# A change to a kernel

A Trainium2 kernel in raw Bass. Each change is traced through the code before it is run; then its result is given, and at the end why.

## The inputs

From the reference program:

~~~python
D_MODEL = 1024
BATCH = 1
SEQ = 512
DEPTH = 1
N_META = 16
ATT_HEADS = 4
ATT_HEAD_DIM = 64
ATT_V_DIM = 2 * ATT_HEAD_DIM
REC_HEADS = 4
REC_DK = 128
REC_DV = 128
ATT_WIDTH = ATT_HEADS * ATT_V_DIM
REC_WIDTH = REC_HEADS * REC_DV
MIX_WIDTH = ATT_WIDTH + REC_WIDTH
COL_SIZES = (
    ATT_HEADS * 2 * ATT_HEAD_DIM,
    ATT_HEADS * 2 * ATT_HEAD_DIM,
    ATT_WIDTH,
    REC_HEADS * REC_DK,
    REC_HEADS * REC_DK,
    REC_WIDTH,
    REC_WIDTH,
)
IN_COLS = sum(COL_SIZES)
SPLIT_POINTS = tuple(int(v) for v in np.cumsum(COL_SIZES)[:-1])
Q_BLOCK = 128
REC_CHUNK = 64
ROPE_THETA = 10000.0
PEER_HEADS = 8
PEER_QUERY_DIM = 256
N_KEYS = 128
N_EXPERTS = N_KEYS * N_KEYS
PEER_TOPK = 16
PEER_BLOCK = 128
EPS = 1e-6
DEPTH_2 = 4
N_MIXERS = 3
EXPAND = 2
D_INNER = EXPAND * D_MODEL
POOL_WINDOWS = (2, 4, 8, 16)
N_POOL_GROUPS = len(POOL_WINDOWS)
POOL_GROUP = D_INNER // N_POOL_GROUPS
CONV_WIDTH = 3
N_HEADS = 16
QK_NOPE_DIM = 128
QK_ROPE_DIM = 64
Q_LORA_RANK = 384
def setup_inputs(seed=0):
    out = dict(first_inputs(seed))
    for name, value in second_inputs(seed + 1).items():
        if name != "x":
            out[name + "_2"] = value
    return out
def setup_inputs(seed=0):
    import zlib
    import numpy as np
    out = dict(_drawn_inputs(seed))
    spreads = {}
    factors = {'diff_lambda_k2': 4.173,
     'pool_norm_2': 2.777,
     'pool_scale_2': 3.941,
     'conv_norm_2': 2.79,
     'mla_norm_2': 8.0,
     'mla_q_norm_2': 8.0,
     'mla_kv_norm_2': 8.0,
     'final_norm_2': 2.795}
    for name, (base, spread) in spreads.items():
        noise = np.random.default_rng([zlib.crc32(name.encode()), seed]).standard_normal(out[name].shape)
        drawn = base * np.exp(spread * noise) if base else spread * noise
        out[name] = __import__('jax').numpy.asarray(drawn.astype(out[name].dtype))
    for name, factor in factors.items():
        out[name] = (out[name] * factor).astype(out[name].dtype)
    return out
~~~

## The kernel

This version passes the check below. Parts that the changes do not touch are left out, as marked.

~~~python
import math
from contextlib import ExitStack
import numpy as np
import concourse.bass as bass
from concourse import mybir
F32 = mybir.dt.float32
F32R = mybir.dt.float32r
BF16 = mybir.dt.bfloat16
PARTS = 3
BATCH = 8
I32 = mybir.dt.int32
U32 = mybir.dt.uint32
# ... lines 13 to 15 left out
P = 128
D = 1024
KD = D // P
T = 512
TT = T // P
M = 16
TM = T + M
TH = T // 2
EPS = 1e-6
# ... lines 25 to 33 left out
KI = DI // P
WINDOWS = (2, 4, 8, 16)
MLA_HEADS = 16
QL, KL = 3, 2
MLA_SCALE = (128 + 64) ** -0.5
COLUMNS = 53200
STAGE = 64
# ... lines 41 to 44 left out
RING = 4
SLAB = 8 * P
# ... lines 47 to 56 left out
SLAB_AT, N_FIRST = _starts(_FIRST, 0)
# ... lines 58 to 68 left out
        for slab in range(start, start + size):
# ... lines 70 to 77 left out
TILE_AT, N_TILES = _starts(
    (("ak", 4), ("aq", 4), ("rf", 4), ("av", 5), ("rq", 4), ("ri", 5), ("rg", 4), ("wo", 8), ("wq", 16), ("sk", 16),
     ("hid", KEYS), ("pin0", 32), ("pgrp0", 16), ("pout0", 8), ("cin", 64), ("cout", 8),
     ("mlat", 6), ("mz", 16), ("mqr", 8), ("mhead", 48), ("mout", 8),
     ("pin1", 32), ("pgrp1", 16), ("pout1", 8)), 0)
# ... lines 83 to 99 left out
def _weight_places(tile):
# ... lines 101 to 103 left out
    first = (QL + KL) * i + (QL if x == "k" else 0)
    return [("w", w // 8, w % 8) for w in range(first, first + (QL if x == "q" else KL))]
def _head_slabs():
    order, last = [], {}
# ... lines 108 to 116 left out
    out, step = {}, 0
    for x in range(RING, len(HEAD_SLABS) + RING):
        step = max(step + 1 if x > RING else 0, step_of.get(HEAD_SLAB_LAST[x - RING], -1) + 1)
# ... lines 120 to 127 left out
    for step, products in at_step.items():
# ... lines 129 to 132 left out
OUT_ORDER, OUT_AT_STEP = _out_order()
# ... lines 134 to 137 left out
        s0, t0 = SLAB_AT[name], TILE_AT[name]
# ... lines 139 to 167 left out
NORMS = (("mix", 8), ("ffn", 8), ("fin1", 0), ("pool0", 8), ("conv", 8), ("mla", 8), ("qlat", 3), ("kvlat", 2), ("pool1", 8), ("fin2", 8))
NORM_I = {name: i for i, (name, _) in enumerate(NORMS)}
NORM_K = dict(NORMS)
NORM_AT, _ = _starts(NORMS, 0)
STREAMED = ("ffn", "pool0", "conv", "mla", "pool1", "fin2")
AHEAD_OF_NORM = ("mix", "ffn", "pool0", "conv", "mla", "pool1")
RAW_AT, _ = _starts([(name, KD) for name in AHEAD_OF_NORM], 0)
RAW_TILES = dict(mix=4, ffn=6, pool0=4, conv=4, mla=6, pool1=4)
SCALED_AT, _ = _starts([(name, RAW_TILES[name]) for name in AHEAD_OF_NORM], 0)
FIRST_OF = dict(mix="ak", ffn="wq", pool0="pin0", conv="cin", mla="mlat", pool1="pin1")
SPLIT_AT, _ = _starts([(name, n) for name, n in NORMS if name in ("mix", "ffn", "pool0", "conv", "mla", "qlat", "kvlat", "pool1")], 0)
# ... lines 179 to 186 left out
def product(pe, out, w, x, start, stop):
    pe.matmul(out, w[1], x[0], start=start, stop=False)
    pe.matmul(out, w[0], x[1], start=False, stop=False)
    return pe.matmul(out, w[0], x[0], start=False, stop=stop)
# ... lines 191 to 197 left out
    def wait(self, n=None):
        self.eng.wait_ge(self.sem, at(self.n if n is None else n, self.i, self.per))
# ... lines 200 to 205 left out
def build(nc, a):
    with ExitStack() as ctx:
        psA = ctx.enter_context(nc.psum_tensor("ring_banks", [P, 4, 512], F32))
        psB = ctx.enter_context(nc.psum_tensor("work_banks", [P, 4, 512], F32))
# ... lines 210 to 225 left out
        def sem(name):
            return ctx.enter_context(nc.semaphore(name))
        hT = region("hT", KD, T)
        xn = region("xn", KD, T)
        spare = region("spare", KD * T)
        xx = rounded("xx", "xn", 2 * KD, T)
# ... lines 232 to 238 left out
        sq = region("sq", 2, TM)
# ... lines 240 to 242 left out
        newt = region("newt", TM)
        token_ms, token_root = [region(f"token_{x}", 2, TT) for x in ("mean", "root")]
        token_rstd = region("token_factor", 2, TT)
        ones = region("ones", P)
        const = region("const", N_CONST)
        par = region("par", N_PAR)
        ident = const[:, 0:P]
# ... lines 250 to 252 left out
        def pcol(name, i=0, n=1):
            c = PAR_AT[name] + i
            return par[:, c:c + n]
# ... lines 256 to 355 left out
        zb_lo = rounded("zb_lo", "zb", KI, T)
# ... lines 357 to 389 left out
        def raw_parts(name, *columns):
            parts = [nc.alloc_sbuf_tensor_at(f"raw_{name}{i}", [P, n, T], F32R, offset=base + 4 * column)[:]
# ... lines 392 to 404 left out
        raw_x = dict(
# ... lines 406 to 408 left out
            conv=raw_parts("conv", (place["y_lo"], KD), (place["y_hi"], KD)),
# ... lines 410 to 437 left out
        z_h = sem("gated_split")
# ... lines 439 to 441 left out
        done = sem("tile_computed")
        out_ = sem("tile_taken")
        sqr = sem("square_ready")
        squ = sem("square_summed")
        tot = sem("streamed_squares_summed")
        n_f = sem("token_factor_ready")
        n_sp = sem("token_factor_spread")
        msr = sem("mean_square_ready")
        roots_in = sem("root_table_in")
        rtr = sem("root_ready")
        xnr = sem("normed_ready")
# ... lines 453 to 530 left out
        s_out = sem("output_written")
        block = ctx.enter_context(nc.Block())
        def slab(s):
            return whi[s % RING], wlo[s % RING]
# ... lines 535 to 540 left out
        def pick(parts, *index):
            return tuple(p[(slice(None),) + index] for p in parts)
        def slab_n(s):
            return s + 1 - 2 * (s > SLAB_AT["sk"])
        def slab_in(eng, s, i=None, per=RING):
            eng.wait_ge(split_v_ if s in VECTOR_SLABS else split, at(LOW_N[s], i, per))
        @block.sync
        def _(sp):
            def load_slab(src, s, j, i=None):
                if s >= RING:
                    step = 0 if i is None else FREED[s] - FREED[s - RING]
                    sp.wait_ge(done, at(FREED[s - RING], i, step))
                piece = src[j] if i is None else src[bass.ds(i * RING + j, 1)].rearrange("o p n -> p (o n)")
                sp.dma_start(slot[s % RING], piece.rearrange("p (k m) -> p k m", k=8)).then_inc(loaded[s % RING], 16)
            def layer(name, n, first=True):
# ... lines 556 to 562 left out
                if name == "mout":
                    for x in range(RING, n):
                        last, k = OUT_ORDER[8 * (x - RING) + 7]
                        if k == 15:
                            sp.wait_ge(done, TILE_AT["mout"] + last + 1)
# ... lines 568 to 581 left out
            for k in range(KD):
                sp.dma_start(hT[:, k, :], a["xT"][:, k, :]).then_inc(s_x[k], 16)
# ... lines 584 to 589 left out
            for name, n in _FIRST[1:]:
                layer(name, n)
                if name == "aq":
                    sp.wait_ge(done, TILE_AT["ak"] + 4)
# ... lines 594 to 603 left out
            def next_u(u, i=None):
                s = U_AT + RING + u
                if u < KEYS - RING:
                    sp.wait_ge(done, at(FREED[s - RING], i, 4))
# ... lines 608 to 618 left out
            last = T // STAGE - 1
            for t in range(T // STAGE):
# ... lines 621 to 626 left out
                if t == last:
                    sp.wait_ge(p_gw[0], (last + 1) // 2 * PIECES * 16)
# ... lines 629 to 632 left out
            sp.wait_ge(p_gw[1], last // 2 * PIECES * 16)
            sp.wait_ge(p_st, STAGE // 4 * (last + 1))
            write_gates(last, 0, p_g0)
# ... lines 636 to 645 left out
            write_gates(last, 1, p_gw[1])
            sp.wait_ge(p_g0, 16)
            group(0, 0, None)
            for u in range(KEYS - TAIL, KEYS):
                next_u(u)
                write_gates(last, u - KEYS + TAIL + 2, p_gw[1])
            for c in range(TAIL + 2, PIECES):
                write_gates(last, c, p_gw[1])
            sp.wait_ge(p_gw[1], last // 2 * PIECES * 16 + (PIECES - 1) * 16)
# ... lines 655 to 657 left out
            with sp.Fori(0, 15) as i:
                for b in range(2):
                    group(2 + b, b, i)
            for s in range(SLAB_AT["pin0"], SLAB_AT["pin0"] + RING):
                load_slab(a["w2"], s, s - N_FIRST - KEYS)
            sp.wait_ge(p_yd, 1)
            sp.dma_start(rcnt, a["counts"]).then_inc(s_tab2, 16)
            for name, n in _SECOND:
                layer(name, n, first=name != "pin0")
# ... lines 667 to 676 stand in the diff
            pool.wait_ge(s_ones, 1)
            def split_slab(s, i=None):
                pool.wait_ge(whr, at(slab_n(s), i, RING))
                w_hi, w_lo = slab(s)
                pool.tensor_tensor(w_lo, slot[s % RING], w_hi.bitcast(F32), ALU.subtract).then_inc(split, 1)
            def split_slabs(s0, n):
                with pool.Fori(0, n // RING) as i:
                    for r in range(RING):
                        split_slab(s0 + r, i)
# ... lines 686 to 712 left out
        def _(pe):
            def norm(name, meta=False):
                n, k0, kn = NORM_I[name], NORM_AT[name], NORM_K[name]
                if n:
                    pe.wait_ge(msr, NORM_I["fin1"] if name == "pool0" else n)
                if name in STREAMED:
                    pe.wait_ge(squ, k0 + kn)
                    for c in range(TT):
                        mm = pe.matmul(psB[:, 3, c:c + 1], newt[:, c * P:(c + 1) * P], ones[:, 0:1], start=True, stop=True)
                    mm.then_inc(tot, 1)
                    return
                for k in range(kn):
                    pe.wait_ge(sqr, k0 + k + 1)
                    if meta:
                        pe.matmul(psB[:, 2, 0:M], ones, sq[:, (k0 + k) % 2, T:TM], start=(k == 0), stop=(k == kn - 1))
                    pe.matmul(psB[:, 3, :], ones, sq[:, (k0 + k) % 2, 0:T],
                              start=(k == 0), stop=(k == kn - 1)).then_inc(squ, 1)
            def spread_tokens(name):
                pe.wait_ge(n_f, STREAMED.index(name) + 1)
                for x in range(2 if name == "pool0" else 1):
                    for c in range(TT):
                        factor = token_rstd[:, x, c:c + 1].to_broadcast([P, P])
                        mm = pe.matmul(psB[:, 2 - x, c * P:(c + 1) * P], factor, ident, start=True, stop=True)
                mm.then_inc(n_sp, 1)
            def sum_heads(first, bank):
                for h in range(HEADS):
                    pe.wait_ge(h_sq, first + h + 1)
# ... lines 740 to 743 left out
            def spread_factor(h, bank):
                for c in range(TT):
                    factor = head_factor[:, h, c:c + 1].to_broadcast([P, P])
                    mm = pe.matmul(psB[:, bank, c * P:(c + 1) * P], factor, ident, start=True, stop=True)
                mm.then_inc(h_sp, 1)
            def free_bank(t, i=None, per=0):
                if t >= RING:
                    pe.wait_ge(out_, at(t - RING + 1, i, per))
                return psA[:, t % RING, :]
            def both_sums(k):
                x = NORM_AT["pool0"] + k
                if k == 0:
                    pe.wait_ge(p_ya, HEADS + 1)
                    pe.wait_ge(msr, NORM_I["fin1"])
                pe.wait_ge(sqr, x + 1)
# ... lines 759 to 761 left out
                mm.then_inc(squ, 1)
            def first_tiles(name):
                s0, t0 = SLAB_AT[FIRST_OF[name]], TILE_AT[FIRST_OF[name]]
                for r in range(RAW_TILES[name]):
# ... lines 766 to 768 left out
                    bank = free_bank(t0 + r)
                    for k in range(8):
# ... lines 771 to 777 left out
                        if k == 7:
                            mm.then_inc(done, 1)
# ... lines 780 to 789 left out
            def first_tiles_of_all():
# ... lines 791 to 794 left out
                for k in range(8):
# ... lines 796 to 801 left out
                    if k == 7:
                        mm.then_inc(done, 1)
# ... lines 804 to 806 left out
                    pe.wait_ge(sqr, k + 1)
                    pe.matmul(psB[:, 3, :], ones, sq[:, k % 2, 0:T], start=k == 0, stop=k == 7).then_inc(squ, 1)
                for r in range(1, 4):
                    slab_in(pe, s0 + r)
                    if r == 2:
                        pe.wait_ge(msr, 1)
# ... lines 813 to 815 left out
            def project8(name, n, x=(xh, xlo), between=None, fresh=None, done_tiles=0):
# ... lines 817 to 842 left out
                first = 4 if fresh or between else 0
# ... lines 844 to 858 left out
            def project16(name, x, ready, base=0):
                s0, t0 = SLAB_AT[name], TILE_AT[name]
                with pe.Fori(0, 2) as i:
                    for r in range(4):
                        bank = free_bank(t0 + r, i, 4)
                        for half in range(2):
                            if r == 0:
                                pe.wait_ge(ready, base + 8 * half + 8)
                            slab_in(pe, s0 + 2 * r + half, i, 8)
                            for k in range(8):
                                mm = product(pe, bank, pick(slab(s0 + 2 * r + half), k),
                                             pick(x, 8 * half + k, slice(0, T)), half + k == 0, half * 8 + k == 15)
                        mm.then_inc(done, 1)
            def tokens_first(name, meta_bank, between):
                s0, t0 = SLAB_AT[name], TILE_AT[name]
                for r in range(4):
                    between(r)
                    slab_in(pe, s0 + r)
                    for t in range(TT + 1):
                        if r == 0 and t < TT:
                            free_bank(t0 + t)
                        bank = psA[:, (t0 + t) % RING, :] if t < TT else psB[0:M, meta_bank, :]
# ... lines 881 to 909 left out
            def filler(name, r, k0, k1):
# ... lines 911 to 913 left out
                bank = psA[:, 0, :]
# ... lines 915 to 965 left out
            def level(lv):
                pe.wait_ge(g_l, lv + 1)
                half = P >> (lv + 1)
# ... lines 969 to 1063 left out
            for r in range(4):
# ... lines 1065 to 1067 left out
                mm.then_inc(done, 1)
            for r in range(4, 8):
                slab_in(pe, s0 + r)
                bank = free_bank(t0 + r)
                for k in range(8):
                    mm = product(pe, bank, pick(slab(s0 + r), k), pick((xh, mixed_lo), k), k == 0, k == 7)
                mm.then_inc(done, 1)
# ... lines 1075 to 1080 left out
            for tt in range(TT):
                for b in range(4):
                    bank = free_bank(t0 + 4 * tt + b)
# ... lines 1084 to 1087 left out
                    mm.then_inc(done, 1)
            def ahead_tile(u, i=None, per=4):
                t = TILE_AT["hid"] + u
                slab_in(pe, U_AT + u, i, per)
                bank = free_bank(t, i, per)
                for k in range(8):
                    mm = product(pe, bank, pick(slab(U_AT + u), k), pick((xh, xlo), k, slice(0, T)), k == 0, k == 7)
                mm.then_inc(done, 1)
            for tt in range(TT):
# ... lines 1097 to 1107 left out
                pe.transpose(b[:, 2 * P:3 * P], gates.rearrange("p h k -> p (h k)"), ident).then_inc(p_tp, 1)
# ... lines 1109 to 1129 left out
            def spread(g, gi, first=False):
                b = g % 2
                for r in range(4):
                    pe.wait_ge(p_w, at(4 * g + r + 1, gi, 8))
                    pe.wait_ge(p_vs, at(4 * g + r + 1, gi, 8))
                    for d in range(KD):
                        mm = product(pe, out_bank(d), pick((vhi[b], vlo[b]), r, slice(d * P, (d + 1) * P)),
                                     (ghi[b][:, :, r, :], glo[b][:, r, :]), first and r == 0, False)
                mm.then_inc(p_y, 1)
            def spread_last(g):
                b = g % 2
                for d in range(KD):
                    for r in range(4):
# ... lines 1143 to 1145 left out
                        mm = product(pe, out_bank(d), pick((vhi[b], vlo[b]), r, slice(d * P, (d + 1) * P)),
# ... lines 1147 to 1150 left out
            spread(0, None, first=True)
# ... lines 1152 to 1157 left out
            def pool_layer(j):
                first_tiles(f"pool{j}")
                project8(f"pin{j}", 32, fresh=(xnr, NORM_AT[f"pool{j}"]), done_tiles=4)
                pe.wait_ge(u_p, 16 * (j + 1))
                name = f"pgrp{j}"
                s0, t0 = SLAB_AT[name], TILE_AT[name]
                with pe.Fori(0, 2) as i:
                    for r in range(4):
                        slab_in(pe, s0 + r, i)
                        for half in range(2):
                            t = 2 * r + half
                            bank = free_bank(t0 + t, i, 8)
                            for k in range(4):
                                x = tuple(v[:, bass.ds(i * 8 + (t // 4 * 4 + k), 1), :].rearrange("p o n -> p (o n)")
# ... lines 1172 to 1178 stand in the diff
            project16("cout", (yh, yb), c_y)
            first_tiles("mla")
            def norm_keys(r):
                if r == 0:
                    norm("kvlat")
            project8("mz", 16, between=norm_keys, fresh=(xnr, NORM_AT["mla"]))
            pe.wait_ge(out_, TILE_AT["mlat"] + 6)
            pe.wait_ge(xnr, NORM_AT["kvlat"] + KL)
            pe.matmul(psB[:, 2, :], rot, lat[:, QL + KL, :], start=True, stop=True).then_inc(s_perm, 1)
# ... lines 1188 to 1192 left out
            for t in range(8):
                bank = free_bank(t0 + t)
                for k in range(QL):
                    w = 3 * t + k
                    if w % 8 == 0:
                        slab_in(pe, s0 + w // 8)
                    mm = product(pe, bank, pick(slab(s0 + w // 8), w % 8), pick((lat_hi, lat_lo), k), k == 0, k == QL - 1)
                mm.then_inc(done, 1)
                if t:
                    rotate_queries(t - 1)
            def head_tile(j):
                ln, (x, i) = (lat_hi, lat_lo), HEAD_TILES[j]
                bank = psA[:, j % 2, :]
                pe.wait_ge(out_, TILE_AT["mhead"] + max(j - 1, 0))
                parts = _weight_places((x, i))
                for k, (kind, slab_i, column) in enumerate(parts):
                    s = SLAB_AT["mhead"] + HEAD_SLABS.index((kind, slab_i))
                    slab_in(pe, s)
                    if x == "v":
                        w = tuple(v.rearrange("p k m -> p (k m)")[:, k * T:(k + 1) * T] for v in slab(s))
                        mm = product(pe, bank, pick(ln, QL + k, slice(i % TT * P, (i % TT + 1) * P)), w, k == 0, k == KL - 1)
# ... lines 1214 to 1216 left out
                mm.then_inc(done, 1)
# ... lines 1218 to 1256 left out
            mout, tout = SLAB_AT["mout"], TILE_AT["mout"]
            def out_product(x):
# ... lines 1259 to 1261 left out
                if k == 0:
# ... lines 1263 to 1266 left out
                    else:
                        free_bank(tout + r)
                if k % 2 == 0:
                    pe.wait_ge(m_y, k // 2 + 1)
                mm = product(pe, psA[:, (tout + r) % RING, :], pick(slab(mout + x // 8), x % 8), pick((xx, mz_lo), k, slice(0, T)),
                             k == 0, k == 15)
                if k == 15:
                    mm.then_inc(done, 1)
# ... lines 1275 to 1287 left out
                    mla_scores(s + 1)
                if n < 2 and tiles:
                    head_tile(tiles[0])
                mla_turn(s)
                if tiles:
                    head_tile(tiles[-1])
                for x in OUT_AT_STEP.get(s, ()):
                    out_product(x)
                mla_weigh(s)
# ... lines 1297 to 1304 stand in the diff
                act.wait_ge(loaded[s % RING], at(16 * (s // RING + 1), i, 16 * per // RING))
                act.activation(whi[s % RING], slot[s % RING], ACT.Copy).then_inc(whr, 1)
            def lat_squares(name, first):
                act.wait_ge(out_, TILE_AT["mlat"] + first + NORM_K[name])
                for k in range(NORM_K[name]):
                    x = NORM_AT[name] + k
                    act.wait_ge(squ, x - 1)
                    act.activation(sq[:, x % 2, 0:T], lat[:, first + k, :], ACT.Square).then_inc(sqr, 1)
            def root_of(name):
                act.wait_ge(msr, NORM_I[name] + 1)
                if name in STREAMED:
                    act.wait_ge(roots_in, STREAMED.index(name) + 1)
                elif name == "fin1":
                    act.wait_ge(roots_in, STREAMED.index("pool0") + 1)
                if name in STREAMED or name == "fin1":
                    x = int(name == "fin1")
                    act.activation(token_root[:, x, :], token_ms[:, x, :], ACT.Abs_reciprocal_sqrt).then_inc(rtr, 1)
                    return
                w = TM if name == "mix" else T
                act.activation(rt[:, 0:w], ms[:, 0:w], ACT.Abs_reciprocal_sqrt).then_inc(rtr, 1)
            def norm(name, ready=None, during=(), behind=(), takes=None, ahead=()):
                k0, kn = NORM_AT[name], NORM_K[name]
                for k in range(kn):
                    if k0 + k >= 2:
                        act.wait_ge(squ, k0 + k - 1)
                    if name == "mix":
                        act.wait_ge(s_x[k], 16)
                    if ready:
                        act.wait_ge(ready[0], ready[1] + k + 1)
                    act.activation(sq[:, (k0 + k) % 2, 0:T], hT[:, k, :], ACT.Square).then_inc(sqr, 1)
                    for s in during[k] if during else ():
                        slab_high(s)
                if name == "mix":
                    act.wait_ge(s_meta, 16)
                    act.activation(meta_sq, hM, ACT.Square).then_inc(xm_q, 1)
                if name in STREAMED:
                    act.activation(token_root[:, 1, 0:1], ones[:, 0:1], ACT.Abs_reciprocal_sqrt).then_inc(roots_in, 1)
# ... lines 1342 to 1375 left out
            def head_root_of(n):
                act.wait_ge(h_ms, n)
                act.activation(head_root, head_ms, ACT.Abs_reciprocal_sqrt).then_inc(h_rt, 1)
            def take_scaled(name, dst, r, func=ACT.Copy):
                act.wait_ge(scl, SCALED_AT[name] + r + 1)
                act.activation(dst, psA[:, (TILE_AT[FIRST_OF[name]] + r) % RING, :], func).then_inc(out_, 1)
            def take(dst, t, i=None, per=0, func=ACT.Copy, rows=P, bank=None):
                act.wait_ge(done, at(t + 1, i, per))
                act.activation(dst, psA[0:rows, t % RING if bank is None else bank, :], func).then_inc(out_, 1)
            def take_key(r):
# ... lines 1386 to 1388 left out
                act.activation(kraw[:, r, M + TH:TM], psB[:, r, 0:TH], ACT.Copy).then_inc(out_, 1)
# ... lines 1390 to 1396 left out
            for r in range(4):
                take(qraw[:, r, :], TILE_AT["aq"] + r)
                slab_high(SLAB_AT["rf"] + r)
                if r == 1:
                    act.activation(late[:, 0, :, 0:TH], xh[:, :, TH:T].bitcast(F32), ACT.Copy).then_inc(late_h, 1)
                if r == 2:
                    act.activation(late[:, 0, :, TH:TH + M], xmh.bitcast(F32), ACT.Copy).then_inc(late_h, 1)
            for r in range(4):
                act.wait_ge(done, TILE_AT["rf"] + r + 1)
                act.activation(kk[:, r, 0:TH], psA[:, (TILE_AT["rf"] + r) % RING, 0:TH], ACT.Sigmoid)
                act.activation(kk[:, r, TH:TM], psB[:, r, 0:TH + M], ACT.Sigmoid).then_inc(out_, 1)
# ... lines 1408 to 1412 left out
            act.wait_ge(done, TILE_AT["av"] + TT + 1)
            for t in range(TT):
                act.activation(av[:, t, :], psA[:, (TILE_AT["av"] + t) % RING, :], ACT.Copy).then_inc(out_, 1)
# ... lines 1416 to 1434 left out
            def take_keys(h):
                act.wait_ge(g_t, h + 1)
                act.activation(kdT[:, h, 0:TT, :], psA[:, 1 + h % 2, :].rearrange("p (a b) -> p a b", b=P), ACT.Copy).then_inc(g_k, 1)
# ... lines 1438 to 1501 left out
            norm("ffn", ready=(out_, TILE_AT["wo"]),
                 during=[(wo + 4 + k,) for k in range(6)] + [(), ()], behind=(wq + 2, wq + 3),
# ... lines 1504 to 1590 left out
            def pairs(s0):
                return [(s0 + 2 * k + 4, s0 + 2 * k + 5) for k in range(7)] + [()]
            mout = SLAB_AT["mout"]
            rest_of_out = [(mout + 7, mout + 8), (mout + 9,), ()] + [(mout + x, mout + x + 1) for x in (10, 12, 14, 16)] + [()]
            def pool_layer(j):
                s0 = SLAB_AT[f"pin{j}"]
                t0 = TILE_AT[f"pin{j}"]
                def first(r):
# ... lines 1599 to 1602 left out
                norm(f"pool{j}", ready=(out_, TILE_AT["mout"]) if j else (p_ya, 0),
                     during=rest_of_out if j else (), behind=(s0 + 2, s0 + 3) if j else (), takes=first)
# ... lines 1605 to 1635 left out
            def lat_root(name):
                act.wait_ge(msr, NORM_I[name] + 1)
                act.activation(rt[:, 0:T], ms[:, 0:T], ACT.Abs_reciprocal_sqrt).then_inc(rtr, 1)
            def lat_highs(name, first):
                for k in range(NORM_K[name]):
                    act.wait_ge(xsc, SPLIT_AT[name] + k + 1)
                    act.activation(lat_hi[:, first + k, :], latn[:, first + k, :], ACT.Copy).then_inc(xhi, 1)
# ... lines 1643 to 1667 left out
            def take_head(j):
# ... lines 1669 to 1674 left out
                take(dst, TILE_AT["mhead"] + j, bank=j % 2)
# ... lines 1676 to 1695 left out
            for s in range(STEPS):
# ... lines 1697 to 1701 left out
                else:
                    copy_turned(s)
                    if s + 1 < STEPS:
                        mla_exp(s + 1)
                if tiles:
                    take_head(tiles[-1])
                if s in HIGH_AT_STEP:
                    slab_high(head0 + HIGH_AT_STEP[s])
# ... lines 1710 to 1716 stand in the diff
            def slab_low(s, i=None, per=RING):
                dve.wait_ge(whr, at(slab_n(s), i, per))
                w_hi, w_lo = slab(s)
                dve.tensor_tensor(w_lo, slot[s % RING], w_hi.bitcast(F32), ALU.subtract).then_inc(split_v_, 1)
            def newton(name, dst, w=T):
                dve.wait_ge(rtr, NORM_I[name] + 1)
                step(dve.scalar_tensor_tensor(newt[:, 0:w], rt[:, 0:w], -0.5, rt[:, 0:w], ALU.mult, ALU.mult))
                step.wait()
                step(dve.tensor_tensor(newt[:, 0:w], newt[:, 0:w], ms[:, 0:w], ALU.mult))
                step.wait()
                step(dve.scalar_tensor_tensor(dst, newt[:, 0:w], 1.5, rt[:, 0:w], ALU.add, ALU.mult))
                step.wait()
            def token_newton(name):
                x = int(name == "fin1")
                mean, root, factor = [v[:, x, :] for v in (token_ms, token_root, token_rstd)]
                dve.wait_ge(rtr, NORM_I[name] + 1)
                step(dve.scalar_tensor_tensor(factor, root, -0.5, root, ALU.mult, ALU.mult))
                step.wait()
                step(dve.tensor_tensor(factor, factor, mean, ALU.mult))
                step.wait()
                return dve.scalar_tensor_tensor(factor, factor, 1.5, root, ALU.add, ALU.mult)
            def token_factors(name):
                first = int(name == "pool0")
                if first:
                    dve.wait_ge(squ, NORM_AT["pool0"] + KD)
                    sums_at = psB[:, 0, 0:2 * TT].rearrange("p (c x) -> p x c", x=2)
                else:
                    dve.wait_ge(tot, STREAMED.index(name) + (name == "ffn"))
                    sums_at = psB[:, 3, 0:TT].unsqueeze(1)
                dve.tensor_scalar(token_ms[:, first, :], sums_at[:, 0, :], 1.0 / D, EPS, ALU.mult, ALU.add).then_inc(msr, 1)
                if name == "pool0":
                    mean, factor = token_ms[:, 0, :], token_rstd[:, 1, :]
# ... lines 1749 to 1754 left out
                    dve.tensor_scalar(mean, mean, EPS, None, ALU.add).then_inc(msr, 1)
                if name == "pool0":
                    step(token_newton(name))
                    step.wait()
                    dve.tensor_tensor(token_rstd[:, 0, :], token_rstd[:, 0, :], token_rstd[:, 1, :], ALU.mult).then_inc(n_f, 1)
                else:
                    token_newton(name).then_inc(n_f, 1)
                dve.wait_ge(n_sp, STREAMED.index(name) + 1)
# ... lines 1763 to 1767 left out
            def scale_first(name, r):
                t = TILE_AT[FIRST_OF[name]] + r
                dve.wait_ge(done, t + 1)
                if name == "mix":
                    dve.tensor_tensor(psA[:, r, 0:TH], psA[:, r, 0:TH], rstd[:, 0:TH], ALU.mult)
                    dve.tensor_tensor(psB[:, r, 0:TH + M], psB[:, r, 0:TH + M], rstd[:, TH:TM], ALU.mult).then_inc(scl, 1)
                    return
                dve.tensor_tensor(psA[:, t % RING, :], psA[:, t % RING, :], rstd[:, 0:T], ALU.mult).then_inc(scl, 1)
            def norm(name, src, dst, g, meta=False, width=D):
                k0, kn = NORM_AT[name], NORM_K[name]
                if name in STREAMED:
                    token_factors(name)
                    factor = psB[:, 2, :]
                else:
                    dve.wait_ge(squ, k0 + kn)
                    w = T
                    if meta:
                        w = TM
                        dve.tensor_scalar(ms[:, T:TM], psB[:, 2, 0:M], 1.0 / width, EPS, ALU.mult, ALU.add)
                    dve.tensor_scalar(ms[:, 0:T], psB[:, 3, :], 1.0 / width, EPS, ALU.mult, ALU.add).then_inc(msr, 1)
                    newton(name, rstd[:, 0:w], w)
                    factor = rstd[:, 0:T]
                if NORM_I[name]:
                    dve.wait_ge(xnr, k0)
                wide = name in SPLIT_AT
                def lo(k):
                    dve.wait_ge(xhi, SPLIT_AT[name] + k + 1)
                    if name.endswith("lat"):
                        x = k + QL * (name == "kvlat")
                        full, low, high = latn[:, x, :], lat_lo[:, x, :], lat_hi[:, x, :]
                    else:
                        full, low, high = normed(name, k), xlo[:, k, :], xh[:, k, :]
                    dve.tensor_tensor(low, full, high.bitcast(F32), ALU.subtract).then_inc(xnr, 1)
                for k in range(kn):
                    if name in FIRST_OF and k in (0, 3, 6):
                        for r in {0: (0, 1), 3: (2,), 6: (3,)}[k]:
                            scale_first(name, r)
                    banks = 2 if name == "mla" else 3
                    if name in STREAMED and wide and k >= banks:
                        dve.wait_ge(xnr, k0 + k - banks + 1)
                    dve.scalar_tensor_tensor(dst(k), src(k), g(k), factor, ALU.mult, ALU.mult).then_inc(xsc if wide else xnr, 1)
                    if wide and k:
                        lo(k - 1)
                if wide:
                    lo(kn - 1)
                for x in range(4, RAW_TILES.get(name, 0)):
                    scale_first(name, x)
                if meta:
                    for k in range(kn):
                        ins = dve.scalar_tensor_tensor(xm[:, k, :], hM[:, k, :], g(k), rstd[:, T:TM], ALU.mult, ALU.mult)
                    ins.then_inc(xm_s, 1)
                    dve.wait_ge(xm_h, 1)
                    dve.wait_ge(xm_s, 1)
                    dve.tensor_tensor(xmlo, xm[:, 0:KD, :], xmh.bitcast(F32), ALU.subtract).then_inc(xm_l, 1)
            def factor_of_heads(n, bank):
                dve.wait_ge(h_su, n)
                sums_of = psB[:, bank, 0:HEADS * TT].rearrange("p (h c) -> p h c", c=TT)
                dve.tensor_scalar(head_ms, sums_of, 1.0 / P, EPS, ALU.mult, ALU.add).then_inc(h_ms, 1)
# ... lines 1826 to 1830 left out
                dve.scalar_tensor_tensor(head_factor, head_factor, 1.5, head_root, ALU.add, ALU.mult).then_inc(h_f, 1)
            def norm_stream(name):
                norm(name, lambda k: hT[:, k, :], lambda k: normed(name, k),
                     lambda k: wfg[:, k:k + 1] if name == "pool0" else pcol(name, k))
            def raw_split(name, k):
# ... lines 1836 to 1839 left out
                dve.scalar_tensor_tensor(low, hT[:, k, :], g, high.bitcast(F32), ALU.mult, ALU.subtract).then_inc(rawr, 1)
            def add_square(name, k):
                x = NORM_AT[name] + k
                dve.wait_ge(sqr, x + 1)
                dve.wait_ge(squ, x)
                total, square = newt[:, 0:T], sq[:, x % 2, 0:T]
                ins = dve.tensor_tensor(total, total, square, ALU.add) if k else dve.tensor_copy(total, square)
                ins.then_inc(squ, 1)
            def add_tiles(name, then, upto=0):
                s0, t0 = SLAB_AT[name], TILE_AT[name]
                for k in range(KD):
                    dve.wait_ge(done, t0 + k + 1)
                    dve.tensor_tensor(hT[:, k, :], hT[:, k, :], psA[:, (t0 + k) % RING, :], ALU.add).then_inc(out_, 1)
                    if then in FIRST_OF:
                        dve.wait_ge(out_, t0 + k + 1)
                        raw_split(then, k)
                    if k:
                        add_square(then, k - 1)
                    for s in range(s0 + 2 * k + 3, min(s0 + 2 * k + 5, upto)):
                        slab_low(s)
                add_square(then, KD - 1)
# ... lines 1861 to 1948 left out
            def key_difference():
                creal = cum[:, :, 0:T].rearrange("p h (c t) -> p h c t", t=P)
                last = creal[:, :, :, P - 1:P].to_broadcast([P, HEADS, TT, P])
# ... lines 1952 to 1957 left out
            def difference(lv):
                half = P >> (lv + 1)
# ... lines 1960 to 1964 left out
            def decayed(lv):
                half = P >> (lv + 1)
# ... lines 1967 to 1970 left out
            def pairs_of(lv):
                half = P >> (lv + 1)
# ... lines 1973 to 2019 left out
            for n in range(1, TT):
                dve.wait_ge(g_u, n + 1)
                dve.wait_ge(g_s, n)
                for h in range(HEADS):
                    ins = dve.scalar_tensor_tensor(state[:, n, h, :], state[:, n - 1, h, :], el[:, h, n - 1:n],
# ... lines 2025 to 2057 left out
            def best16(rows):
                first, cut, second = [], [], []
# ... lines 2060 to 2131 left out
            def onehots(t0, i):
                every = iota16.unsqueeze(1).to_broadcast([P, BATCH, P])
                low = 0
                for x in range(2 * STAGE // BATCH):
# ... lines 2136 to 2144 left out
                    for part, gate_part in enumerate((gate1, gate2, rest2)):
                        ins = dve.tensor_tensor(oneI[:, part, b:b + BATCH, :], hits, row(gate_part), ALU.mult)
                        if part < PARTS - 1:
                            step(ins)
                    ins.then_inc(p_oh, 2)
# ... lines 2150 to 2180 left out
            for d in range(KD):
                dve.wait_ge(p_yd, d + 1)
                bank = psA[:, d, :] if d < 4 else psB[:, d - 4, :]
                dve.tensor_tensor(hT[:, d, :], hT[:, d, :], bank, ALU.add).then_inc(p_ya, 1)
                dve.wait_ge(p_ya, d + 1)
                raw_split("pool0", d)
            def pool_layer(j):
# ... lines 2188 to 2194 left out
                def pool_tile(g, m, i):
# ... lines 2196 to 2215 left out
                    if m >= 2:
                        slab_low(s0 + 2 * m + 4, i)
                for m in range(4):
                    pool_tile(0, m, None)
                if j == 0:
                    for k in range(KD):
                        step(dve.scalar_tensor_tensor(hT[:, k, :], hT[:, k, :], pcol("fin1", k), first_rstd, ALU.mult, ALU.mult))
# ... lines 2223 to 2233 left out
                with dve.Fori(0, 2) as i:
                    step.enter(i, 8)
                    for r in range(8):
                        dve.wait_ge(done, at(t0 + r + 1, i, 8))
                        z = zb[:, bass.ds(i * 8 + r, 1), :].rearrange("p o n -> p (o n)")
                        dve.scalar_tensor_tensor(z, psA[:, (t0 + r) % RING, :],
                                                 par[:, bass.ds(i * 8 + (PAR_AT[f"pscale{j}"] + r), 1)], z,
                                                 ALU.mult, ALU.mult).then_inc(out_, 1)
                        dve.wait_ge(out_, at(t0 + r + 1, i, 8))
                        high = xx[:, bass.ds(i * 8 + r, 1), 0:T].rearrange("p o n -> p (o n)")
                        step(dve.tensor_copy(high, z))
                        step.wait()
                        dve.tensor_tensor(zb_lo[:, bass.ds(i * 8 + r, 1), :].rearrange("p o n -> p (o n)"), z,
                                          high.bitcast(F32), ALU.subtract).then_inc(z_h, 1)
                        if r % 2:
# ... lines 2249 to 2256 stand in the diff
            norm_stream("conv")
            def conv_w(k, m, i):
                c = PAR_AT["convw"] + 16 * k + m
                return par[:, c:c + 1] if i is None else par[:, bass.ds(i + c, 1)]
            def conv_tile(m, i):
                t0, w0 = TILE_AT["cin"] + 4 * m, cin + 4 * m
                c, h, b, z = (cbuf[:, x, :] for x in range(4))
                dve.wait_ge(out_, at(t0 + 2, i, 4))
                step(dve.tensor_tensor(chpad[:, 2:T + 2], c, h, ALU.mult))
                step.wait()
                if m:
                    slab_low(w0 + 3, i)
                step(dve.tensor_scalar(cacc[:, 0, :], chpad[:, 0:T], conv_w(0, m, i), None, ALU.mult))
                step.wait()
                step(dve.scalar_tensor_tensor(cacc[:, 1, :], chpad[:, 1:T + 1], conv_w(1, m, i), cacc[:, 0, :], ALU.mult, ALU.add))
                step.wait()
                step(dve.scalar_tensor_tensor(cacc[:, 0, :], chpad[:, 2:T + 2], conv_w(2, m, i), cacc[:, 1, :], ALU.mult, ALU.add))
                step.wait()
                if m:
                    slab_low(w0 + 4, i)
# ... lines 2277 to 2279 left out
                if m:
                    slab_low(w0 + 5, i)
# ... lines 2282 to 2331 left out
            for t in range(-1, 8):
# ... lines 2333 to 2339 left out
                dve.tensor_tensor(dst, dst, rn, ALU.add).then_inc(s_rope, 1)
# ... lines 2341 to 2354 left out
            def mla_gate(p):
                dve.wait_ge(m_v, TT * (p + 1))
                dve.tensor_tensor(mz[:, 2 * p:2 * p + 2, :], psA[:, 2:4, :], mz[:, 2 * p:2 * p + 2, :], ALU.mult).then_inc(m_z, 1)
            def mla_split(p):
                z, high = mz[:, 2 * p:2 * p + 2, :], xx[:, 2 * p:2 * p + 2, :]
# ... lines 2360 to 2368 left out
                    mla_gate(p - 1)
                if s + 1 < STEPS:
                    mla_max(s + 1)
                    mla_weights(s + 1)
                if n == 1 and p:
                    mla_split(p - 1)
            mla_gate(PAIRS - 1)
            mla_split(PAIRS - 1)
# ... lines 2377 to 2383 stand in the diff
def _slabs(tiles):
    n, _, k, _ = tiles.shape
    flat = tiles.transpose(0, 2, 1, 3).reshape(n * k, P, P)
    return flat.reshape(n * k // 8, 8, P, P).transpose(0, 2, 1, 3).reshape(-1, P, SLAB)
def _columns(v):
    return np.asarray(v).reshape(-1, P).T
def _constants():
    p = np.arange(P)
# ... lines 2392 to 2406 left out
    reset = np.ones((HEADS, TM), np.float32)
# ... lines 2408 to 2414 left out
def _layout(x):
    f = np.ascontiguousarray
    w_in = x["w_in"][0]
    part = {}
    for name, c in zip(("aq", "ak", "av", "rq", "rf", "ri", "rg"), range(0, 7 * 512, 512)):
        part[name] = w_in[:, c:c + 512]
# ... lines 2421 to 2432 left out
    conv = [_slabs(np.stack([c[1], c[2], c[0], c[3]], axis=1).reshape(4 * KI, P, KD, P)),
# ... lines 2434 to 2439 left out
    parts = {("w", i): tiles[8 * i:8 * i + 8].transpose(1, 0, 2).reshape(P, SLAB) for i in range(MLA_HEADS * (QL + KL) // 8)}
# ... lines 2441 to 2472 left out
~~~

## The check

Each version is built for the chip and then run in the instruction-level simulator with its race detector on. The run must end, and the outputs must be finite and agree with the reference within bounds. A version can fail by a data race, a semaphore race, a deadlock, NaN or inf, wrong values, a read of memory that it has not written, or a refusal by the build. The simulator fills memory that was never written with NaN and refuses most reads of bytes that still belong to an earlier tile.

## Change 1, to the kernel above

~~~diff
--- before.py
+++ after.py
@@ -667,10 +667,12 @@
                 if name == "mlat":
                     sp.wait_ge(done, TILE_AT["cout"] + 8)
                     sp.dma_start(posi.bitcast(I32), a["positions"]).then_inc(s_tab2, 16)
-            for k in range(KD):
-                sp.wait_ge(xnr, NORM_AT["fin2"] + k + 1)
-                sp.dma_start(a["out"][:, k, :], xn[:, k, :]).then_inc(s_out, 16)
-            sp.wait_ge(s_out, 16 * KD)
+            for half in range(2):
+                columns = slice(half * TH, half * TH + TH)
+                for k in range(0, KD, 1 + half):
+                    sp.wait_ge(xnr, NORM_AT["fin2"] + half * KD + k + 1)
+                    sp.dma_start(a["out"][:, k, columns], xn[:, k, columns]).then_inc(s_out, 16)
+            sp.wait_ge(s_out, 16 * 2 * KD)
         @block.gpsimd
         def _(pool):
             pool.memset(ones, 1.0).then_inc(s_ones, 1)
@@ -1172,7 +1174,8 @@
                                           for v in (pooledh, pooled))
                                 mm = product(pe, bank, pick(slab(s0 + r), 4 * half + k), x, k == 0, k == 3)
                             mm.then_inc(done, 1)
-                project16(f"pout{j}", (xx, zb_lo), z_h, 16 * j)
+                if j == 0:
+                    project16("pout0", (xx, zb_lo), z_h)
             pool_layer(0)
             first_tiles("conv")
             project8("cin", 64, fresh=(xnr, NORM_AT["conv"]), done_tiles=4)
@@ -1297,8 +1300,50 @@
             for x in range(OUT_AT_STEP[STEPS - 1].stop, len(OUT_ORDER)):
                 out_product(x)
             pool_layer(1)
-            norm("fin2")
-            spread_tokens("fin2")
+            s0, t0 = SLAB_AT["pout1"], TILE_AT["pout1"]
+            for r in range(6):
+                bank = free_bank(t0 + r)
+                for k in range(16):
+                    if r == 0 and k % 8 == 0:
+                        pe.wait_ge(z_h, 16 + k + 8)
+                    if k % 8 == 0:
+                        slab_in(pe, s0 + 2 * r + k // 8)
+                    mm = product(pe, bank, pick(slab(s0 + 2 * r + k // 8), k % 8), pick((xx, zb_lo), k, slice(0, T)), k == 0, k == 15)
+                mm.then_inc(done, 1)
+            last = STREAMED.index("fin2")
+            def half_sums(half, parts):
+                for c in range(TT // 2):
+                    for x, part in enumerate(parts):
+                        mm = pe.matmul(psB[:, 3, c:c + 1], part[:, c * P:(c + 1) * P], ones[:, 0:1],
+                                       start=x == 0, stop=x == len(parts) - 1)
+                mm.then_inc(tot, 1)
+            def half_spread(half):
+                pe.wait_ge(n_f, last + half + 1)
+                for c in range(TT // 2):
+                    factor = token_rstd[:, 0, 2 * half + c:2 * half + c + 1].to_broadcast([P, P])
+                    mm = pe.matmul(psB[:, 2, c * P:(c + 1) * P], factor, ident, start=True, stop=True)
+                mm.then_inc(n_sp, 1)
+            end = NORM_AT["fin2"]
+            for half in range(2):
+                columns = slice(half * TH, half * TH + TH)
+                for r in (6, 7):
+                    bank = (psA[:, (t0 + r) % RING, 0:TH], psB[:, r - 6, 0:TH])[half]
+                    if half == 0:
+                        free_bank(t0 + r)
+                    for k in range(16):
+                        if half == 0 and k % 8 == 0:
+                            slab_in(pe, s0 + 2 * r + k // 8)
+                        if (half, r, k) == (1, 6, 8):
+                            pe.wait_ge(squ, end + 8)
+                            half_sums(0, (newt[:, 0:TH],))
+                        mm = product(pe, bank, pick(slab(s0 + 2 * r + k // 8), k % 8), pick((xx, zb_lo), k, columns), k == 0, k == 15)
+                    mm.then_inc(done, 1)
+                    if (half, r) == (1, 6):
+                        half_spread(0)
+            pe.wait_ge(squ, end + 9)
+            pe.wait_ge(sqr, end + 10)
+            half_sums(1, (newt[:, TH:T], sq[:, 1, 0:TH]))
+            half_spread(1)
         @block.scalar
         def _(act):
             def slab_high(s, i=None, per=RING):
@@ -1710,7 +1755,31 @@
                 if s in OUT_HIGH_AT_STEP:
                     slab_high(SLAB_AT["mout"] + OUT_HIGH_AT_STEP[s])
             pool_layer(1)
-            norm("fin2", ready=(out_, TILE_AT["pout1"]), during=pairs(SLAB_AT["pout1"])[:6] + [(), ()])
+            end, tout, last = NORM_AT["fin2"], TILE_AT["pout1"], STREAMED.index("fin2")
+            slabs = pairs(SLAB_AT["pout1"])[:6]
+            def half_root(half):
+                act.wait_ge(msr, NORM_I["fin2"] + half + 1)
+                act.activation(token_root[:, 0, 2 * half:2 * half + 2], token_ms[:, 0, 2 * half:2 * half + 2],
+                               ACT.Abs_reciprocal_sqrt).then_inc(rtr, 1)
+            for x in range(10):
+                act.wait_ge(squ, end + x - 1)
+                act.wait_ge(out_, tout + x + 1)
+                if x < 6:
+                    act.activation(sq[:, x % 2, 0:T], hT[:, x, :], ACT.Square).then_inc(sqr, 1)
+                    for s in slabs[x]:
+                        slab_high(s)
+                else:
+                    half = (x - 6) // 2
+                    act.activation(sq[:, x % 2, 0:TH], hT[:, 6 + x % 2, half * TH:half * TH + TH], ACT.Square).then_inc(sqr, 1)
+                if x == 5:
+                    act.wait_ge(rtr, NORM_I["fin2"])
+                    act.activation(token_root[:, 1, 0:1], ones[:, 0:1], ACT.Abs_reciprocal_sqrt).then_inc(roots_in, 1)
+                if x == 8:
+                    half_root(0)
+            half_root(1)
+            for k in range(1, KD, 2):
+                act.wait_ge(xnr, end + KD + k + 1)
+                act.dma_start(a["out"][:, k, TH:T], xn[:, k, TH:T]).then_inc(s_out, 16)
         @block.vector
         def _(dve):
             step = Steps(dve, own)
@@ -2249,8 +2318,9 @@
                             slab_low(s0 + r // 2 + 3, i)
                     step.leave(2)
                 s0 = SLAB_AT[f"pout{j}"]
-                add_tiles(f"pout{j}", "fin2" if j else "conv", s0 + 16)
-                dve.wait_ge(out_, TILE_AT[f"pout{j}"] + 8)
+                if j == 0:
+                    add_tiles("pout0", "conv", s0 + 16)
+                    dve.wait_ge(out_, TILE_AT["pout0"] + 8)
             pool_layer(0)
             step(dve.memset(chpad[:, 0:2], 0.0))
             cin = SLAB_AT["cin"]
@@ -2377,7 +2447,54 @@
             add_tiles("mout", "pool1")
             dve.wait_ge(out_, TILE_AT["mout"] + 8)
             pool_layer(1)
-            norm_stream("fin2")
+            s0, t0, end, last = SLAB_AT["pout1"], TILE_AT["pout1"], NORM_AT["fin2"], STREAMED.index("fin2")
+            def add_to(x, k, columns, bank):
+                dve.wait_ge(done, t0 + x + 1)
+                dve.tensor_tensor(hT[:, k, columns], hT[:, k, columns], bank, ALU.add).then_inc(out_, 1)
+            def sum_square(x, columns):
+                dve.wait_ge(sqr, end + x + 1)
+                dve.wait_ge(squ, end + x)
+                total, square = newt[:, columns], sq[:, x % 2, 0:columns.stop - columns.start]
+                ins = dve.tensor_tensor(total, total, square, ALU.add) if x else dve.tensor_copy(total, square)
+                ins.then_inc(squ, 1)
+            for k in range(6):
+                add_to(k, k, slice(0, T), psA[:, (t0 + k) % RING, :])
+                if k:
+                    sum_square(k - 1, slice(0, T))
+                for s in range(s0 + 2 * k + 3, min(s0 + 2 * k + 5, s0 + 16)):
+                    slab_low(s)
+            for s in range(s0 + 15, s0 + 16):
+                slab_low(s)
+            sum_square(5, slice(0, T))
+            first, second = slice(0, TH), slice(TH, T)
+            for k in (6, 7):
+                add_to(k, k, first, psA[:, (t0 + k) % RING, 0:TH])
+                sum_square(k, first)
+            def half_factor(half):
+                mean, root, factor = [v[:, 0, 2 * half:2 * half + 2] for v in (token_ms, token_root, token_rstd)]
+                dve.wait_ge(tot, last + half)
+                dve.tensor_scalar(mean, psB[:, 3, 0:2], 1.0 / D, EPS, ALU.mult, ALU.add).then_inc(msr, 1)
+                dve.wait_ge(rtr, NORM_I["fin2"] + half + 1)
+                step(dve.scalar_tensor_tensor(factor, root, -0.5, root, ALU.mult, ALU.mult))
+                step.wait()
+                step(dve.tensor_tensor(factor, factor, mean, ALU.mult))
+                step.wait()
+                dve.scalar_tensor_tensor(factor, factor, 1.5, root, ALU.add, ALU.mult).then_inc(n_f, 1)
+            def scale_half(half):
+                columns = (first, second)[half]
+                dve.wait_ge(n_sp, last + half + 1)
+                for k in range(KD):
+                    dve.scalar_tensor_tensor(xn[:, k, columns], hT[:, k, columns], pcol("fin2", k), psB[:, 2, 0:TH],
+                                             ALU.mult, ALU.mult).then_inc(xnr, 1)
+            half_factor(0)
+            add_to(8, 6, second, psB[:, 0, 0:TH])
+            sum_square(8, second)
+            dve.wait_ge(out_, t0 + 8)
+            scale_half(0)
+            add_to(9, 7, second, psB[:, 1, 0:TH])
+            half_factor(1)
+            dve.wait_ge(out_, t0 + 10)
+            scale_half(1)
 def _tiles(w):
     k, n = w.shape
     return w.reshape(k // P, P, n // P, P).transpose(2, 1, 0, 3)
~~~

### Trace

1. The diff, hunk by hunk.
 - SP: the output leaves in halves, `xn[:, k, columns]`. SP sends all k for half 0 and even k for half 1, and waits for `s_out` at `16 * 2 * KD`.
 - PE `pool_layer`: `project16` now runs only for j == 0.
 - PE tail: pout1 tiles 0 to 5 whole, and tiles 6 and 7 in two column halves. Half 0 goes to `psA`, half 1 to `psB[:, 0]` and `psB[:, 1]`. Sums go to `psB[:, 3, 0:2]` and the spread to `psB[:, 2]`; `done`, `tot` and `n_sp` are raised.
 - ACT tail: ten squares x = 0..9 into `sq[:, x % 2]`, two `half_root` calls, and odd-k output DMAs.
 - DVE `pool_layer`: `add_tiles` now runs only for j == 0.
 - DVE tail: `add_to`, `sum_square`, `half_factor`, `scale_half`.

2. Bases. `NORM_AT` runs mix 0, ffn 8, fin1 16, pool0 16, conv 24, mla 32, qlat 40, kvlat 43, pool1 45, fin2 53, so end = 53. `NORM_I["fin2"]` = 9. `STREAMED.index("fin2")` = 5, so last = 5. Write t0 for `TILE_AT["pout1"]`, which is also ACT's `tout`.

3. Output count. SP issues 8 DMAs for half 0 and 4 for half 1 (k = 0, 2, 4, 6), and ACT issues k = 1, 3, 5, 7. That is 16 × 16 = 256 = `16 * 2 * KD`. SP's half 1 waits for `xnr` at 53 + 8 + k + 1, and ACT uses `end + KD + k + 1`, the same numbers. Each slice is written by `scale_half` in that order. This closes.

4. Slabs. The removed `add_tiles` called `slab_low` for s0+3 to s0+15. The new loop over k = 0..5 covers 3 to 14, and `range(s0 + 15, s0 + 16)` covers 15. ACT's `pairs(...)[:6]` gives (4,5) to (14,15) at x = 0..5, as before. Slabs 12 to 15 serve tiles 6 and 7 in both halves. They are the last four slabs and nothing is loaded over them, so half 1 may reread them without a new wait.

5. Does the parity change of `sq` hurt? The last pool1 square has index 52 and sits in slot 0, and fin2's x = 0 also writes slot 0. Its wait `squ >= end + x - 1` is 52, which alone leaves index 52 unsummed. The same activation also waits for `out_ >= tout + 1`, raised by DVE's `add_to(0, ...)`. DVE reaches that only after pool1's `dve.wait_ge(tot, ...)`, and PE raises `tot` only after `pe.wait_ge(squ, k0 + kn)` = 53. Ordered. For x = 1 the slot's last user is index 51, and for x ≥ 2 the wait names the sum of x − 2. At x = 9 it is `squ >= 61`, the sum of x = 7. This closes.

6. Sums. `sum_square(0..8)` takes `squ` from 53 to 62 = end + 9. x = 0..5 cover full width, 6 and 7 cover `newt[:, 0:TH]`, and 8 covers `newt[:, TH:T]`. PE adds x = 9 from `sq[:, 1, 0:TH]` after `sqr >= end + 10`. Each column of token sums receives eight squares. In `half_sums(1, ...)` column c = 0 closes before c = 1's start flag clears the bank's bits; the Trainium skill's PSUM page says such a clear touches bits and leaves data, so column 0 keeps its sum. The half-0 sums, issued inside the open group of `psB[:, 0]`, are in bank 3, another zero region.

7. Counters of the factor chain.
 - `msr` is 9 after pool1; `half_factor` makes it 10 and 11, and `half_root` waits for 10 and 11.
 - `tot` is 4 after pool1 (pool0 raises none), then 5 and 6, matching `last + half`.
 - `n_f` and `n_sp` are 5, then 6 and 7, matching `last + half + 1`.
 - `rtr` is 9 after pool1. DVE waits for `NORM_I["fin2"] + half + 1`, 10 and 11. These values agree.

8. PE in half 0: tile 6 needs `out_ >= t0 + 3` and tile 7 needs t0 + 4, given by early `add_to` calls. `done` becomes t0 + 7 and t0 + 8. DVE adds both first halves, taking `out_` to t0 + 8, and sums x = 6 and 7, taking `squ` to 61.
 ACT reaches x = 6 with `squ >= 58` and `out_ >= tout + 7`, and x = 7 with `squ >= 59` and `out_ >= tout + 8`; both are met, and `sqr` reaches 61. PE in half 1, r = 6, k = 8 waits for `squ >= 61`, met, then raises `tot` to 5 and `done` to t0 + 9. It then waits in `half_spread(0)` for `n_f >= 6`.

9. DVE after `sum_square(7)`. The next call is `half_factor(0)`: `tot >= 5` is met and `msr` becomes 10. Then comes `dve.wait_ge(rtr, NORM_I["fin2"] + half + 1)`, that is `rtr >= 10`. Only after it does the DVE stream hold `add_to(8, 6, second, psB[:, 0, 0:TH])`, which raises `out_` from t0 + 8 to t0 + 9.

10. Who raises `rtr` to 10? `half_root(0)` on ACT, called under `if x == 8:` at the bottom of the loop body. Before it in the same trip stand `act.wait_ge(squ, end + x - 1)` = 60, met, and `act.wait_ge(out_, tout + x + 1)` = `out_ >= tout + 9`. `out_` is tout + 8 at this point.
 Its next increment is `add_to(8, ...)`, behind DVE's wait for `rtr >= 10`. ACT waits for DVE's add and DVE waits for ACT's root. The call at x == 8 would have to precede that trip's `out_` wait to be reachable.

11. Could another increment break the circle? For `out_`, the removed `norm` used `ready=(out_, TILE_AT["pout1"])` with k + 1, and the removed DVE code ended at `out_ >= TILE_AT + 8`. The count therefore starts at t0, and the printed tail has only the DVE's `add_to` raising it. PE and SP raise none here.
 For `rtr`, the old `token_newton("fin2")` waited for the same 10 as its only guard on the fresh root. The new ACT loop at x = 5 waits for exactly 9, the value pool1 leaves. The printed ACT tail raises `rtr` only in `half_root`. No third source exists, and timing cannot alter the cycle.

12. The others stall behind it: PE may not pass `half_spread(0)` without `n_f` = 6, and SP waits for `xnr >= 54`, which `scale_half(0)` never supplies.

13. Remaining place: `psB[:, 3, 0:2]` is rewritten by `half_sums(1, ...)` after `squ >= 62`, which follows `half_factor(0)`'s read and its `rtr` wait on DVE. No race is found there, though it is never reached.

14. Weighing: the counts, slabs, `sq` slots and banks close. The circle of steps 9 and 10, ACT at `out_ >= tout + 9` and DVE at `rtr >= 10`, is certain on every schedule, and no output piece can be sent before it. The forecast is a deadlock.

Verdict before the run: it deadlocks (chance of passing: 2 in 100).

### Result

The version deadlocked.

~~~text
DeadlockException: Deadlock detected!
simulate(): machine quiescent with 46 timeline(s) still parked — deadlock:
  core 0 I-14133: parked on SemWait { wait: SyncWait { sync_type: semaphore, id: 142, ant_name: Some("token_factor_ready"), wait_mode: sem_ge_imm, wait_value: Some(6), wait_reg: None }, receive_overhead_ns: 29 }
  cor
~~~

## Trying a fix

Steps 9 and 10 found it. The message shows one timeline parked on `token_factor_ready` (`n_f`) at 6, `half_spread(0)`'s wait in step 12; the rest is cut. `half_root(0)` must run after square 7 and before trip 8's `out_` wait, so its trigger moves to `x == 7`.

~~~diff
--- before.py
+++ after.py
@@ -1775,5 +1775,5 @@
                     act.wait_ge(rtr, NORM_I["fin2"])
                     act.activation(token_root[:, 1, 0:1], ones[:, 0:1], ACT.Abs_reciprocal_sqrt).then_inc(roots_in, 1)
-                if x == 8:
+                if x == 7:
                     half_root(0)
             half_root(1)
~~~

After square 7, `squ` reaches 61 and PE raises `tot` to 5. DVE raises `msr` to 10, ACT answers with `rtr` 10, and `add_to(8)` can then release square 8. Half 1 repeats this with 6, 11 and 11. The new risk is a race the deadlock hid: `scale_half(0)` writes `xn`, likely under `xx`, while PE reads `xx`. Their columns are disjoint, and `psB[:, 2]` is rewritten only after `n_f` 7, so passing is likely. Chance of passing: 87 in 100.

The patched version passed the check.

The run confirms that the patched version ends and passes the check's race and value tests; it was not run on a chip. The patch cures the fault and gives up no overlap: square 8 needs `add_to(8, ...)`, which DVE issues only after `rtr` 10. The halved tiles and outputs stay. That `xn` lies under `xx` was marked likely; the printed line `xx = rounded("xx", "xn", 2 * KD, T)` points to it, though the body of `rounded` is left out. Another place to mend is on DVE: with `add_to(8, ...)` before `half_factor(0)`, ACT's `out_` wait at x = 8 is met, since PE raises `done` to t0 + 9 before it waits for `n_f`. That order would make the factor of half 0 wait for the second half of tile 6.

## Why change 1 failed

The rule comes from the code: each stream runs its waits in order, so a call must stand before any wait that needs its result. Before the change, DVE ran `add_tiles` and waited for all eight adds before `norm_stream("fin2")`, so no add stood behind a root.

A chip would hang as well, since the waits are in the program; the Trainium skill's page on debugging hangs lists unsatisfiable semaphore waits as a cause. Not run there.

The trace in hindsight. The forecast was right. Steps 9 and 10 decided it, and step 12 placed PE at the wait that the message prints. Step 4's claim that nothing is loaded over slabs 12 to 15 leans partly on left-out loading lines, and step 11's "No third source exists" was shown for the printed tail only; the deadlock supports the latter. The pass of the patched version agrees with the counts, slabs and `sq` slots closed in steps 3 to 8 and 13, as far as the simulator checks.

To carry over. When a tail is split into halves and one engine's loop both waits on a counter and calls the step that lets that counter advance, compare the trip's entry wait with the last value the other engine reaches before it blocks on that call.
